# A change to a kernel

A Trainium2 kernel in Tile. Each change is traced through the code before it is run; then its result is given, and at the end why.

## The inputs

From the reference program:

~~~python
D_MODEL = 1024
BATCH = 1
SEQ = 512
DEPTH = 1
GRID_W = 64
CTX_LEN = 256
N_HEADS = 8
N_KV_HEADS = 2
HEAD_DIM = 128
ATTN_DIM = N_HEADS * HEAD_DIM
KV_DIM = N_KV_HEADS * HEAD_DIM
Q_BLOCK = 128
ROPE_THETA = 10000.0
ROPE_AXIS_DIM = HEAD_DIM // 2
SSM_DIM = 512
SSM_GROUP = 16
N_SSM_GROUPS = SSM_DIM // SSM_GROUP
SSM_STATE = 64
N_DIRECTIONS = 2
DT_MIN = 1e-3
DT_MAX = 1e-1
N_BRANCHES = 2
Q_END = ATTN_DIM
K_END = Q_END + KV_DIM
V_END = K_END + KV_DIM
U_END = V_END + SSM_DIM
D_IN = U_END + N_BRANCHES * D_MODEL
D_FF = 2816
CONV_W = 3
N_MOD = 6
EPS = 1e-6
kernel_name = 'hybrid_s5_gqa_convffn_dit_prefix'
~~~

## The kernel

This version passes the check below. Parts that the changes do not touch are left out, as marked.

~~~python
import math
from contextlib import ExitStack
import concourse.bass as bass
import concourse.tile as tile
from concourse import mybir
from concourse._compat import with_exitstack
from concourse.tile_scheduler import get_on_chip_tiles_written_by_instruction
F32 = mybir.dt.float32
F32R = mybir.dt.float32r
I32 = mybir.dt.int32
AF = mybir.ActivationFunctionType
OP = mybir.AluOpType
AX = mybir.AxisListType
D = 1024
KT = 8
L = 512
LC = 256
HEADS = 8
KVH = 2
HD = 128
REP = HEADS // KVH
NKEY = LC + L
NJ = 22
EPS = 1e-6
# ... lines 25 to 31 stand in the diff
WAB_V = ()
WO_V = (1, 3, 5, 7)
MODS_ATT = [[0], [1], [2], [3], [4], [5], [6], [7]]
NP = 7
NPT = 2
QN = 1
NGA = 8
FILL = [[("glu", 2 * i), ("glu", 2 * i + 1)] for i in range(4)] + [[]] * 4
MAGIC = 12582912.0
TWO_PI = 2.0 * math.pi
TWO_PI_LO = 6.283185005187988
PI_LO = 3.1415925025939941
C1 = 6.28125
C2 = 0.0019350051879882812
C3 = TWO_PI - C1 - C2
# ... lines 47 to 56 stand in the diff
    V, A, G, T, S = nc.vector, nc.scalar, nc.gpsimd, nc.tensor, nc.sync
    sb = ctx.enter_context(tc.tile_pool(name="sb", bufs=1))
    phase = ExitStack()
    scr = phase.enter_context(tc.tile_pool(name="ssm", bufs=1))
    def tz(shape, tag, bufs=1, dt=F32):
        return tl(shape, tag, bufs, dt, scr)
    pp = ctx.enter_context(tc.tile_pool(name="pp", bufs=1, space=bass.MemoryType.PSUM))
    def tl(shape, tag, bufs=1, dt=F32, pool=None):
        return (pool or sb).tile([128] + list(shape), dt, tag=tag, name=tag, bufs=bufs)
    def t2(n=512):
        return tl([n], "tg", 4)
    SLOTS = {"x8": 2, "h8": 4, "c8": 2, "y8": 1, "w8": 2, "g12": 2, "k12": 1}
    def k8(tag, shape, dt=F32):
        return tl(shape, tag, SLOTS[tag], dt)
    def rows(tag, dt=F32R, alloc=k8):
        t = [alloc(tag, [4, 512], dt) for _ in range(2)]
        return [t[i // 4][:, i % 4] for i in range(8)]
    def bank(name="ps", tag="a"):
        return pp.tile([128, 512], F32, tag=tag, name=name, bufs=2)
# ... lines 76 to 79 left out
    def table(name):
        i = A.preload_act_table_set(name).ins
        for p in acts["run"]:
            nosync(i, p)
        acts["load"], acts["run"] = i, [i]
    def act(*a, **k):
        i = A.activation(*a, **k).ins
        nosync(i, acts["load"])
        acts["run"].append(i)
    def bank2(name="ps2"):
        return pp.tile([128, 2, 512], F32, tag="s", name=name, bufs=2)
    def f(x):
        return x.bitcast(F32)
    last = [None]
    def mm(ps, l, r, start, stop):
        last[0] = T.matmul(ps, l, r, start=start, stop=stop).ins
    def mm3(ps, l, r, start, stop):
        mm(ps, l[0], r[0], start, False)
        mm(ps, l[1], r[0], False, False)
        mm(ps, l[0], r[1], False, stop)
    def split(src, hi, lo, eng=V):
        A.copy(hi, src)
        eng.tensor_tensor(lo, src, f(hi), op=OP.subtract)
    def weight(src, shape, eng=G, to=None):
        h, l = to or (tl(shape, "wh", 2, F32R), tl(shape, "wl", 2, F32R))
        n, c = (shape[0], shape[1]) if len(shape) > 1 else (1, shape[0])
        step = max(1, 512 // c)
        for i in range(0, n, step):
            m = min(step, n - i)
            pieces = (src, h, l) if len(shape) == 1 else (src[:, i:i + m], h[:, i:i + m], l[:, i:i + m])
            r = tl([m, c] if len(shape) > 1 else [c], "wr", WR)
            S.dma_start(r, pieces[0])
            split(r, pieces[1], pieces[2], eng)
        return h, l
    def ap_of(base, dims, part=None):
        return bass.AP(tensor=base.tensor, offset=base.offset, ap=[base.ap[0]] + dims)
    def in_order():
        seen, last = set(), {}
        for i in list(nc.cur_bb.bb.instructions):
            for t in get_on_chip_tiles_written_by_instruction(i):
                if t.name in seen:
                    continue
                seen.add(t.name)
# ... lines 123 to 126 left out
    pv = tl([PV_N], "pv")
    S.dma_start(pv, io["pv"])
    sp = tz([96], "sp")
    S.dma_start(sp, io["sp"])
    sd = tl([4], "sd")
    cst = tl([CS_N], "cst")
    S.dma_start(cst, io["cst"])
    ident = cst[:, CS_ID:CS_ID + 128]
    ones = tl([128], "ones")
    G.memset(ones, 1.0)
    cc = tl([8], "cc")
    for i, val in enumerate([EPS, 0.5 * math.pi, MAGIC, 1.0, 0.0, 0.0, 1.0]):
        G.memset(cc[:, i:i + 1], val)
    eps, half_pi, magic, pick = cc[:, 0:1], cc[:, 1:2], cc[:, 2:3], cc[:, 3:7]
    wms = {}
    def load_wm():
        k = len(wms)
        if k < KT:
            wms[k] = k8("w8" if k & 2 else "g12", [KT, 256])
            S.dma_start(wms[k], io["wmA"][k])
    x = [None] * 8
    cx = k8("y8", [KT, LC])
    i = 0
    for what in LOADS:
        if what == "x":
            xt = k8("x8", [4, L])
            S.dma_start(xt, io["x"][:, 4 * i:4 * i + 4])
            x[4 * i:4 * i + 4] = [xt[:, j] for j in range(4)]
            i += 1
        elif what == "c":
            S.dma_start(cx, io["ctx"])
            S.dma_start(sd, io["sd"])
        else:
            load_wm()
    table("natural_log_exp_and_others")
    cs = tl([16], "cs")
    cin = pv[:, PV_C:PV_C + 16]
    act(cs, cin, AF.Exp, scale=-1.0)
    V.tensor_scalar(cs, cs, 1.0, None, op0=OP.add)
    V.reciprocal(cs, cs)
    V.tensor_tensor(cs, cs, cin, op=OP.mult)
    cz = tl([KT, 32], "cz")
# ... lines 169 to 174 stand in the diff
            return
        sq = t2(acc.shape[1])
        A.activation(sq, src, AF.Square)
        if i < last:
            V.tensor_tensor(acc, acc, sq, op=OP.add)
        else:
            mm(ps, ones, acc, True, False)
            mm(ps, ones, sq, False, True)
    def rstd_of(ps, n, dst, scale, b):
        act(dst, ps, AF.Ln, scale=scale, bias=b)
# ... lines 185 to 194 stand in the diff
    rs_c = rstd_first(lambda k: cx[:, k], LC)
    sc1b = tl([8], "sc1b")
    V.tensor_scalar(sc1b, pv[:, PV_BMOD + 8:PV_BMOD + 16], 1.0, None, op0=OP.add)
    am = tl([KT, 2], "am")
    shm = tl([KT, 2], "shm")
    hh, hl = rows("h8"), rows("h8")
    ch, cl = k8("c8", [KT, LC], F32R), k8("c8", [KT, LC], F32R)
    def vec_mat(ps, n, terms):
        for j, (l, r) in enumerate(terms):
            c = 32 * (j % 4)
            last[0] = T.matmul(ps[c:c + 32, 0:n], l, r, start=j < 4, stop=j >= len(terms) - 4, tile_position=(0, c)).ins
# ... lines 206 to 212 stand in the diff
        for v in range(2):
            mm(ps[:, 256 + 2 * v:258 + 2 * v], row[:, 128 * v:128 * v + 128], sel, True, True)
        finish(k, ps[:, 256:258], ps[:, 258:260])
    def finish(k, sh, sc):
        V.scalar_tensor_tensor(am[:, k], sc, sc1b[:, k:k + 1],
                               pv[:, PV_N1 + k:PV_N1 + k + 1].to_broadcast([128, 2]), op0=OP.add, op1=OP.mult)
        V.tensor_scalar(shm[:, k], sh, pv[:, PV_BMOD + k:PV_BMOD + k + 1], None, op0=OP.add)
    ul = [bank2("ul") for _ in range(2)]
    uc = [bank("uc", "b") for _ in range(2)]
    sums = mod_sums(0)
    for k in range(KT):
        n = k
        wh, wl = weight(io["wu"][k], [512], V if n in WU_V else G)
        load_wm()
        load_wm()
# ... lines 228 to 460 stand in the diff
        for k in range(KT):
            mm3(ps, (w[0][:, k], w[1][:, k]), (hh[k], hl[k]), k == 0, k == KT - 1)
        return ps
    rc, rsn = tl([512], "rc"), tl([512], "rsn")
    S.dma_start(rc, io["rope"][0])
    S.dma_start(rsn, io["rope"][1])
    def rope(ps, qk, o, t1, t2):
        A.mul(t2, ps, pv[:, PV_QK + qk:PV_QK + qk + 1])
        G.tensor_tensor(o, t2, rc, op=OP.mult)
        for a, b in ((slice(0, 64), slice(64, 128)), (slice(64, 128), slice(0, 64))):
            G.tensor_tensor(t1[a], t2[b], rsn[b], op=OP.mult)
        G.tensor_tensor(o, o, t1, op=OP.add)
    kk = k8("g12", [2, KVH, NKEY], F32R)
    table("natural_log_exp_and_others")
    kh, kl = kk[:, 0], kk[:, 1]
    for g in range(KVH):
        w = weight(io["wk"][g], [KT, 128])
        for n, off in ((LC, 0), (L, LC)):
            ps = bank("kp")[:, :n]
            for k in range(KT):
                mm3(ps, (w[0][:, k], w[1][:, k]), (hh[k], hl[k]) if off else (ch[:, k], cl[:, k]), k == 0, k == KT - 1)
            ss = bank("kss")[:, :n]
            sq = t2()
            A.activation(sq[:, :n], ps, AF.Square)
            mm(ss, ones, sq[:, :n], True, True)
            kr = t2(n)
            if off:
                rope(ps, 1, kr, t2(), t2())
            else:
                A.mul(kr, ps, pv[:, PV_QK + 1:PV_QK + 2])
            rs = sq[:, :n]
            rstd_of(ss, n, rs, 1.0 / HD, eps)
            G.tensor_tensor(kr, kr, rs, op=OP.mult)
# ... lines 494 to 508 stand in the diff
    for j in range(6):
        ps = bank("vp")[:, :256]
        for k in range(KT):
            if j < 2:
                st_ = (ch[:, k, 128 * j:128 * j + 128], cl[:, k, 128 * j:128 * j + 128])
            else:
                st_ = (hh[k][:, 128 * j - 256:128 * j - 128], hl[k][:, 128 * j - 256:128 * j - 128])
            w = wv_[k // 4]
            mm3(ps, st_, (w[0][:, k % 4], w[1][:, k % 4]), k == 0, k == KT - 1)
        split(ps, vh[:, j], vl[:, j])
    ms = rows("x8", F32)
    for i in range(8):
        act(ms[i], proj(io["wgs"], i, "a", V), AF.Tanh, scale=0.5)
    ga = rows("c8", F32)
    def gate_attn(i, eng):
        act(ga[i], proj(io["wga"], i, "a", eng), AF.Tanh, scale=0.5)
# ... lines 525 to 528 left out
    scr = phase.enter_context(tc.tile_pool(name="attn", bufs=1))
    mods = tl([4, KT], "mods")
    def more_mods(i, after):
        v, half = divmod(i, 2)
        ws2 = []
        for w in range(2):
            wm = tz([4, 512], "wmb", 2)
            nosync(S.dma_start(wm, io["wmB"][i, w]).ins, after)
            ws2 += [(cz[:, 4 * w + j], wm[:, j]) for j in range(4)]
        ps = bank("mods", "b")
        vec_mat(ps, 512, ws2)
        row = t2()
        A.copy(row, ps)
        for t in range(4):
            mm(ps[:, t:t + 1], row[:, 128 * t:128 * t + 128], sel[:, 0:1], True, True)
        o = PV_BMOD + 16 + 8 * v + 4 * half
        V.tensor_tensor(mods[:, v, 4 * half:4 * half + 4], ps[:, 0:4], pv[:, o:o + 4], op=OP.add)
    yh, yl = k8("w8", [4, 512], F32R), k8("w8", [4, 512], F32R)
    table("gelu_apprx_tanh_and_others")
    act(y, y, AF.Gelu_apprx_tanh)
    split(y, yh, yl)
    def glu(i):
        w = weight(io["wglu"][i], [4, 256])
        pa, pb = bank("ga"), bank("gb", "b")
        for p, o in ((pa, 0), (pb, 128)):
            for k in range(4):
                mm3(p, (w[0][:, k, o:o + 128], w[1][:, k, o:o + 128]), (yh[:, k], yl[:, k]), k == 0, k == 3)
# ... lines 556 to 562 stand in the diff
        V.tensor_scalar(xv, ss, EPS * HD, None, op0=OP.add)
        V.tensor_scalar(y.bitcast(I32), xv.bitcast(I32), -0.5, float(0x5f3759df), op0=OP.mult, op1=OP.add)
        for _ in range(3):
            V.tensor_tensor(t, y, y, op=OP.mult)
            V.scalar_tensor_tensor(t, t, -0.5, xv, op0=OP.mult, op1=OP.mult)
            V.scalar_tensor_tensor(y, t, 1.5, y, op0=OP.add, op1=OP.mult)
    def query(h):
        ps = proj(io["wq"], h, "b")
        sq = t2()
        A.activation(sq, ps, AF.Square)
        qr = t2()
        rope(ps, 0, qr, t2(), t2())
        qh, ql = tz([512], "qh", 2, F32R), tz([512], "ql", 2, F32R)
        split(qr, qh, ql)
        return qh, ql, sq
    def query_norm(qh, ql, sq):
        ssp = bank("qss")
        for b in range(4):
            mm(ssp[:, b:b + 1], sq[:, 128 * b:128 * b + 128], ones[:, 0:1], True, True)
        rq = tz([4], "rq", 2)
# ... lines 583 to 586 left out
    for h in range(HEADS):
        g = h // REP
        if h % 4 == 0:
            for o, t in zip((ah, al), ("k12", "y8") if h < 4 else ("w8", "w8")):
                t = k8(t, [4, 512], F32R)
                o += [t[:, i] for i in range(4)]
        qh, ql, rq = nxt[h]
        P = [tz([NKEY], "P", NP) for _ in range(4)]
        sm_, nb = tz([4], "sum", 2), tz([4], "nb", 2)
        for b in range(4):
            sc_ = bank2("sc")
            qs = (qh[:, 128 * b:128 * b + 128], ql[:, 128 * b:128 * b + 128])
            mm3(sc_[:, 0], qs, (kh[:, g, 0:512], kl[:, g, 0:512]), True, True)
            mm3(sc_[:, 1, 0:256], qs, (kh[:, g, 512:768], kl[:, g, 512:768]), True, True)
            sv = sc_.rearrange("p a b -> p (a b)")[:, 0:NKEY]
            V.tensor_reduce(nb[:, b:b + 1], sv, axis=AX.X, op=OP.max)
            V.scalar_tensor_tensor(nb[:, b:b + 1], nb[:, b:b + 1], -1.0, rq[:, b:b + 1], op0=OP.mult, op1=OP.mult)
            act(P[b], sv, AF.Exp, scale=rq[:, b:b + 1], bias=nb[:, b:b + 1], accum_out=sm_[:, b:b + 1])
            V.reciprocal(sm_[:, b:b + 1], sm_[:, b:b + 1])
            V.tensor_scalar(P[b], P[b], sm_[:, b:b + 1], None, op0=OP.mult)
        for kind, i in FILL[h]:
            glu(i) if kind == "glu" else gate_attn(i, G)
        if h + 2 < HEADS:
            nxt.append(query(h + 2))
        po = bank("po", "b")
        for j in range(6):
            tps = bank("tps")
            for b in range(4):
                T.transpose(tps[:, 128 * b:128 * b + 128], P[b][:, 128 * j:128 * j + 128], ident)
            pth, ptl = tz([512], "pth", NPT, F32R), tz([512], "ptl", NPT, F32R)
            split(tps, pth, ptl)
            vs = slice(128 * g, 128 * g + 128)
# ... lines 619 to 626 left out
    for i in range(8):
        tg = t2()
        w = weight(io["wab"][i], [KT, 128], V if i in WAB_V else G)
        if i < PAB2:
            if i % 2 == 0:
                pab2 = bank2("pab2")
            ps = pab2[:, i % 2]
        else:
            ps = bank("pab")
        for k in range(KT):
            mm3(ps, (w[0][:, k], w[1][:, k]), (ah[k], al[k]), k == 0, k == KT - 1)
        V.scalar_tensor_tensor(tg, ga[i], 1.0, ps, op0=OP.add, op1=OP.mult)
        V.scalar_tensor_tensor(tg, tg, 2.0, ms[i], op0=OP.mult, op1=OP.add)
        split(tg, mh[i], ml[i])
    g1q, a2 = tl([KT], "g1q"), tl([KT], "a2")
    V.tensor_scalar(g1q, g1, 0.25, None, op0=OP.mult)
    V.scalar_tensor_tensor(a2, sc2, 1.0, pv[:, PV_N2:PV_N2 + 8], op0=OP.add, op1=OP.mult)
# ... lines 644 to 663 left out
    fh, fl = rows("t8", alloc=t8), rows("t8", alloc=t8)
# ... lines 665 to 677 left out
    def norm2(c):
        rstd_of(sps[:, c], 256, rs2[:, c], 1.0 / D, eps)
        for k in range(KT):
            t = t2(256)
            V.scalar_tensor_tensor(t, x1[k][:, c], a2[:, k:k + 1], rs2[:, c], op0=OP.mult, op1=OP.mult)
            acts["run"].append(A.activation(fh[k][:, c], t, AF.Identity, bias=sh2[:, k:k + 1]).ins)
            V.scalar_tensor_tensor(fl[k][:, c], t, sh2[:, k:k + 1], f(fh[k][:, c]), op0=OP.add, op1=OP.subtract)
# ... lines 685 to 688 left out
    table("silu_and_others")
    acth, actl = [], []
    for tag, n in (("w8", 4), ("c8", 4), ("h8", 4), ("h8", 4), ("g12", 6)):
        for o in (acth, actl):
            t = k8(tag, [n, 512], F32R)
            o += [t[:, i] for i in range(n)]
    for j in range(NJ):
        zs = []
        ws2 = [weight(io["wup"][j, half], [KT, 128]) for half in range(2)]
        if j < 2:
            both = bank2("up2")
            for c in halves:
                for half, w in enumerate(ws2):
                    for k in range(KT):
                        mm3(both[:, half, c], (w[0][:, k], w[1][:, k]), (fh[k][:, c], fl[k][:, c]), k == 0, k == KT - 1)
        for half, w in enumerate(ws2):
            if j < 2:
                ps = both[:, half]
            else:
                ps = bank("up")
                for k in range(KT):
                    mm3(ps, (w[0][:, k], w[1][:, k]), (fh[k], fl[k]), k == 0, k == KT - 1)
            i = half * NJ + j
            cw = [pv[:, PV_CW + 44 * t + i:PV_CW + 44 * t + i + 1] for t in range(3)]
            z = tz([512], "zc", 4)
            A.activation(z, ps, AF.Identity, scale=cw[1], bias=pv[:, PV_CB + i:PV_CB + i + 1])
            V.scalar_tensor_tensor(z[:, 1:512], ps[:, 0:511], cw[0], z[:, 1:512], op0=OP.mult, op1=OP.add)
            V.scalar_tensor_tensor(z[:, 0:511], ps[:, 1:512], cw[2], z[:, 0:511], op0=OP.mult, op1=OP.add)
            zs.append(z)
        sg = t2()
        act(sg, zs[1], AF.Silu)
        G.tensor_tensor(sg, sg, zs[0], op=OP.mult)
        split(sg, acth[j], actl[j])
    fps = bank("fn", "b")
    accs = tz([512], "accs")
    table("natural_log_exp_and_others")
    rsf = t2()
    for i in range(8):
        ws2 = []
        for q in range(3):
            n = (8, 8, 6)[q]
            if i == 7 and q != 1:
                both = [t8("t8", [16, 128], F32R) for _ in range(2)]
            to = None if i < 7 else [b[:, 8 * (q % 2):8 * (q % 2) + n] for b in both]
            w = weight(io["wdn"][i][:, 8 * q:8 * q + n], [n, 128], G, to)
            ws2 += [(w[0][:, k], w[1][:, k]) for k in range(n)]
            if i < 7:
                if q == 0:
                    ps = bank("down")
                for j in range(8 * q, 8 * q + n):
                    mm3(ps, ws2[j], (acth[j], actl[j]), j == 0, j == NJ - 1)
        for c in [slice(0, 512)] if i < 7 else halves:
            if i == 7:
                ps = bank("down")
                for j in range(NJ):
                    mm3(ps[:, c], ws2[j], (acth[j][:, c], actl[j][:, c]), j == 0, j == NJ - 1)
            V.scalar_tensor_tensor(x1[i][:, c], ps[:, c], g2[:, i:i + 1], x1[i][:, c], op0=OP.mult, op1=OP.add)
            sum_squares(accs[:, c], x1[i][:, c], i, 7, fps[:, c])
            A.mul(x1[i][:, c], x1[i][:, c], pv[:, PV_FN + i:PV_FN + i + 1])
            if i == 7:
                rstd_of(fps[:, c], 256, rsf[:, c], 1.0 / D, eps)
                for q in range(8):
                    (G if q % 3 == 1 else V).tensor_tensor(x1[q][:, c], x1[q][:, c], rsf[:, c], op=OP.mult)
                    if q % 2:
                        S.dma_start(out[:, q - 1:q + 1, c], xts[q // 4][:, q % 4 - 1:q % 4 + 1, c])
    in_order()
def _layout(i):
    import numpy as np
    def cols(a):
        return a.reshape(-1, 128).T
    a = {k: np.asarray(v) for k, v in i.items()}
# ... lines 760 to 766 stand in the diff
    io["pv"] = np.concatenate([
        cols(a["b_mod"][0]), cols(a["norm1_w"][0]), cols(a["norm2_w"][0]), cols(a["final_norm_w"]),
        np.stack([qn[perm], kn[perm]], 1), cond,
        np.concatenate([cols(a["conv_w"][0, t]) for t in range(3)], 1), cols(a["conv_b"][0])], 1)
# ... lines 771 to 777 stand in the diff
    bl = lambda re, im: np.stack([re, im], 1).reshape(128, 2, 4, 8, -1).transpose(2, 0, 1, 3, 4)
# ... lines 779 to 796 stand in the diff
    c_, s_ = np.cos(an), np.sin(an)
    io["rope"] = np.stack([np.concatenate([c_, c_], 0), np.concatenate([s_, -s_], 0)]).astype(dt)
    wm = a["w_mod"][0].reshape(8, 128, 6, 8, 128)
    io["wmA"] = wm[:, :, 0:2].transpose(3, 1, 0, 2, 4).reshape(8, 128, 8, 256)
    io["wmB"] = wm[:, :, 2:].reshape(2, 4, 128, 8, 512).transpose(3, 0, 2, 1, 4)
    w = a["w_in"][0]
    q, k, v, u, gs = w[:, :1024], w[:, 1024:1280], w[:, 1280:1536], w[:, 1536:2048], w[:, 2048:]
    def tiles(m, n=128):
        return m.reshape(m.shape[0] // 128, 128, m.shape[1] // n, n).transpose(2, 1, 0, 3)
    io["wq"] = tiles(q.reshape(D, HEADS, HD)[:, :, perm].reshape(D, -1))
    io["wk"] = tiles(k.reshape(D, KVH, HD)[:, :, perm].reshape(D, -1))
    io["wv"] = v.reshape(2, 4, 128, 256).transpose(0, 2, 1, 3)
# ... lines 809 to 816 stand in the diff
def kernel(**inputs):
    import numpy as np
    import concourse.bacc as _bacc
    from concourse.bass_utils import run_bass_kernel_spmd as _run
    arrays = _layout(inputs)
    nc = _bacc.Bacc("TRN2", target_bir_lowering=False, num_devices=1, dynamic_dma_scratch_size=1024)
    io = {n: nc.dram_tensor(n, v.shape, mybir.dt.from_np(v.dtype), kind="ExternalInput").ap() for n, v in arrays.items()}
    out = nc.dram_tensor("out", (128, KT, L), F32, kind="ExternalOutput").ap()
    with tile.TileContext(nc, schedule_with_timeline_sim=True) as tc:
        hybrid_layer_kernel(tc, io, out)
    r = _run(nc, [arrays], core_ids=[0])
    got = np.asarray(r.results[0]["out"])
    return np.ascontiguousarray(got.transpose(1, 0, 2).reshape(D, L).T)[None]
~~~

## The check

Each version is built for the chip and then run in the instruction-level simulator with its race detector on. The run must end, and the outputs must be finite and agree with the reference within bounds. A version can fail by a data race, a semaphore race, a deadlock, NaN or inf, wrong values, a read of memory that it has not written, or a refusal by the build. The simulator fills memory that was never written with NaN and refuses most reads of bytes that still belong to an earlier tile. Tile gives a tile its slot at its first write; tiles of one tag take their slots in the order in which the code first writes them, while other ready work may be reordered; a deadlock over slots is found when the kernel is built.

## Change 1, to the kernel above

~~~diff
--- before.py
+++ after.py
@@ -25,7 +25,6 @@
 WR = 3
 LOADS = "xxcww"
 WU_V = ()
-DISC_V = 0
 PO2 = 2
 PO3 = 0
 PAB2 = 2
@@ -47,10 +46,13 @@
 PV_BMOD, PV_N1, PV_N2, PV_FN = 0, 48, 56, 64
 PV_QK, PV_C, PV_CW, PV_CB = 72, 74, 90, 222
 PV_N = 266
-CS_ID, CS_KA, CS_KB = 0, 128, 128 + 104
-CS_E = 128 + 104 + 128
-CS_N = CS_E + 32
-SEC = 208
+CS_ID, CS_KA, CS_KB = 0, 128, 128 + 48
+CS_E = 128 + 48 + 128
+CS_D = CS_E + 2
+CS_N = CS_D + 16
+TC = 8
+NC = (L + LC) // TC
+NL = L // TC
 @with_exitstack
 def hybrid_layer_kernel(ctx: ExitStack, tc: tile.TileContext, io, out):
     nc = tc.nc
@@ -169,6 +171,98 @@
     G.memset(cz, 0.0)
     V.tensor_copy(cz[:, :, 0:2], cs.rearrange("p (k m) -> p k m", m=2))
     sel = cst[:, CS_E:CS_E + 2]
+    zt = tz([20, 32], "zt")
+    zn = []
+    def sm(name):
+        zn.append(name)
+        return zt[:, len(zn) - 1]
+    def tt(o, a, b, op, eng=V):
+        eng.tensor_tensor(o, a, b, op=op)
+    lr, li, ld = sp[:, 0:32], sp[:, 32:64], sp[:, 64:96]
+    dtt, ldt, mag, rho, ang = sm("dt"), sm("ldt"), sm("mag"), ld, sm("ang")
+    act(dtt, ld, AF.Exp)
+    tt(ldt, lr, dtt, OP.mult)
+    act(mag, ldt, AF.Exp)
+    act(rho, ldt, AF.Exp, scale=float(TC))
+    tt(ang, li, dtt, OP.mult)
+    def wrap(a, r, n):
+        V.tensor_scalar(n, a, 1.0 / TWO_PI, MAGIC, op0=OP.mult, op1=OP.add)
+        V.tensor_scalar(n, n, MAGIC, None, op0=OP.subtract)
+        V.scalar_tensor_tensor(r, n, -C1, a, op0=OP.mult, op1=OP.add)
+        V.scalar_tensor_tensor(r, n, -C2, r, op0=OP.mult, op1=OP.add)
+        V.scalar_tensor_tensor(r, n, -C3, r, op0=OP.mult, op1=OP.add)
+    z1, z2, ang8 = sm("n"), sm("n2"), sm("a8")
+    r1, r8 = sm("r1"), sm("r8")
+    wrap(ang, r1, z1)
+    V.tensor_scalar(r1, r1, PI_LO, -PI_LO, op0=OP.min, op1=OP.max)
+    table("silu_and_others")
+    sn, co, ab = sm("sn"), sm("co"), sm("ab")
+    act(sn, r1, AF.Sin)
+    A.activation(ab, r1, AF.Abs)
+    act(co, ab, AF.Sin, scale=-1.0, bias=half_pi)
+    V.tensor_scalar(ang8, ang, float(TC), None, op0=OP.mult)
+    wrap(ang8, r8, z2)
+    fr, fhi, flo = sm("fr"), sm("fhi"), sm("flo")
+    V.tensor_scalar(fr, r8, 1.0 / TWO_PI, None, op0=OP.mult)
+    V.tensor_scalar(fhi, fr, 192.0, None, op0=OP.add)
+    V.tensor_scalar(fhi, fhi, 192.0, None, op0=OP.subtract)
+    tt(flo, fr, fhi, OP.subtract)
+    pw = tz([8, 2, 32], "tab", 2)
+    pf = tz([8, 2, 32], "tab", 2)
+    tt(pw[:, 0, 0], mag, co, OP.mult)
+    tt(pw[:, 0, 1], mag, sn, OP.mult)
+    def cmul(o, a, b, n):
+        c1, c2 = tz([8, 32], "bb", 2)[:, 0:n], tz([8, 32], "bb", 2)[:, 0:n]
+        br, bi = (b[:, None, i].to_broadcast([128, n, 32]) for i in range(2))
+        tt(c1, a[:, :, 0], br, OP.mult)
+        tt(c2, a[:, :, 1], bi, OP.mult)
+        tt(o[:, :, 0], c1, c2, OP.subtract)
+        tt(c1, a[:, :, 0], bi, OP.mult)
+        tt(c2, a[:, :, 1], br, OP.mult)
+        tt(o[:, :, 1], c1, c2, OP.add)
+    cmul(pw[:, 1:2], pw[:, 0:1], pw[:, 0], 1)
+    cmul(pw[:, 2:4], pw[:, 0:2], pw[:, 1], 2)
+    cmul(pw[:, 4:8], pw[:, 0:4], pw[:, 3], 4)
+    den, nr, c1, c2 = sm("den"), sm("nr"), sm("c1"), sm("c2")
+    tt(c1, lr, lr, OP.mult)
+    tt(c2, li, li, OP.mult)
+    tt(den, c1, c2, OP.add)
+    V.reciprocal(den, den)
+    V.tensor_scalar(nr, pw[:, 0, 0], 1.0, None, op0=OP.subtract)
+    ni = pw[:, 0, 1]
+    tt(c1, nr, lr, OP.mult)
+    tt(c2, ni, li, OP.mult)
+    tt(c1, c1, c2, OP.add)
+    tt(pf[:, 0, 0], c1, den, OP.mult)
+    tt(c1, ni, lr, OP.mult)
+    tt(c2, nr, li, OP.mult)
+    tt(c1, c1, c2, OP.subtract)
+    tt(pf[:, 0, 1], c1, den, OP.mult)
+    cmul(pf[:, 1:8], pw[:, 0:7], pf[:, 0], 7)
+    ws, hs = tz([2, 32, 8], "ws"), tz([2, 32, 8], "hs")
+    for o, i, up in ((ws, pf, 0), (hs, pw, 0)):
+        iv = i.rearrange("p e r (c d) -> p d r c e", d=2)
+        ov = o.rearrange("p r (c d) e -> p d r c e", d=2)
+        A.copy(ov[:, 0], iv[:, 0])
+        A.copy(ov[:, 1], iv[:, 1, :, :, ::-1])
+    ka = cst[:, CS_KA:CS_KA + 48].rearrange("p (c a) -> p c a", c=8)
+    kb = cst[:, CS_KB:CS_KB + 128].rearrange("p (c a) -> p c a", c=8)
+    wa, wb = tz([32, 6], "wa"), tz([32, 16], "wb")
+    for kk, w, n in ((ka, wa, 6), (kb, wb, 16)):
+        def by_s(t):
+            return t.rearrange("p (s c) a -> p s (c a)", s=4)
+        kx = kk.rearrange("p c a -> p (c a)")[:, None].to_broadcast([128, 4, 8 * n])
+        fh = fhi[:, :, None].to_broadcast([128, 32, n])
+        fl = flo[:, :, None].to_broadcast([128, 32, n])
+        ta, tq = tz([32, n], "p", 3), tz([32, n], "p", 3)
+        A.copy(by_s(ta), kx)
+        tt(tq, ta, fl, OP.mult)
+        tt(ta, ta, fh, OP.mult)
+        tt(w, ta, tq, OP.add)
+        V.tensor_scalar(tq, ta, MAGIC, None, op0=OP.add)
+        V.tensor_scalar(tq, tq, MAGIC, None, op0=OP.subtract)
+        tt(w, w, tq, OP.subtract)
+    table("natural_log_exp_and_others")
     def sum_squares(acc, src, i, last, ps):
         if i == 0:
             A.activation(acc, src, AF.Square)
@@ -185,10 +279,10 @@
         act(dst, dst, AF.Exp, scale=-0.5)
     def rstd_first(src, n):
         ps = bank("n1", "b")[:, :n]
-        acc = tz([n], "ts", 2)
+        acc = tz([n], "p", 3)
         for k in range(KT):
             sum_squares(acc, src(k), k, KT - 1, ps)
-        rs = tz([n], "st", 2)
+        rs = tz([n], "rs" if n == L else "rsc")
         rstd_of(ps, n, rs, 1.0 / D, eps)
         return rs
     rs_x = rstd_first(lambda k: x[k], L)
@@ -206,7 +300,7 @@
     def mod_sums(k):
         ps = bank("mod")
         vec_mat(ps, 256, [(cz[:, j], wms[k][:, j]) for j in range(KT)])
-        row = tz([256], "row", 2)
+        row = tz([256], "bb", 2)
         V.tensor_copy(row, ps[:, 0:256])
         return ps, row
     def mod_turn(k, ps, row):
@@ -228,233 +322,154 @@
         turning, sums = sums, mod_sums(k + 1) if k + 1 < KT else None
         mod_turn(k, *turning)
         for src, rs, hi, lo, m in ((x[k], rs_x, hh[k], hl[k], 0), (cx[:, k], rs_c, ch[:, k], cl[:, k], 1)):
-            V.tensor_tensor(src, src, rs, op=OP.mult)
-            A.activation(hi, src, AF.Identity, scale=am[:, k, m:m + 1], bias=shm[:, k, m:m + 1])
-            A.activation(src, src, AF.Identity, scale=am[:, k, m:m + 1], bias=shm[:, k, m:m + 1])
-            V.tensor_tensor(lo, src, f(hi), op=OP.subtract)
+            V.scalar_tensor_tensor(src, src, am[:, k, m:m + 1], rs, op0=OP.mult, op1=OP.mult)
+            A.activation(hi, src, AF.Identity, bias=shm[:, k, m:m + 1])
+            V.scalar_tensor_tensor(lo, src, shm[:, k, m:m + 1], f(hi), op0=OP.add, op1=OP.subtract)
         for s in range(4):
             sl = slice(128 * s, 128 * s + 128)
             w = (wh[:, sl], wl[:, sl])
             mm3(ul[s // 2][:, s % 2], w, (hh[k], hl[k]), n == 0, n == KT - 1)
             mm3(uc[s // 2][:, 256 * (s % 2):256 * (s % 2) + 256], w, (ch[:, k], cl[:, k]),
                 n == 0 and s % 2 == 0, n == KT - 1 and s % 2 == 1)
-    u = tl([16, 192], "k12")
+    us_ = []
     dram = ctx.enter_context(tc.tile_pool(name="dram", bufs=1, space=bass.MemoryType.DRAM))
     for s in range(4):
-        us = tz([4, 192], "p", 2)
-        A.copy(us[:, :, 0:64], uc[s // 2][:, 256 * (s % 2):256 * (s % 2) + 256].rearrange("p (t c) -> p t c", t=4))
-        A.copy(us[:, :, 64:192], ul[s // 2][:, s % 2].rearrange("p (c t) -> p t c", t=4))
-        ud = dram.tile([128, 4, 192], F32, tag="ud", name="ud", bufs=4)
+        us = k8("g12", [TC, NC + NL])
+        lat = ul[s // 2][:, s % 2].rearrange("p (c t) -> p t c", t=TC)[:, ::-1]
+        A.copy(us[:, :, NL:NC], uc[s // 2][:, 256 * (s % 2):256 * (s % 2) + 256].rearrange("p (t c) -> p t c", t=TC))
+        A.copy(us[:, :, 0:NL], lat)
+        V.tensor_copy(us[:, :, NC:NC + NL], lat)
+        ud = dram.tile([128, TC, NC + NL], F32, tag="ud", name="ud", bufs=4)
         S.dma_start(ud, us)
-        for t in range(4):
-            S.dma_start(u[32 * t:32 * t + 32, 4 * s:4 * s + 4], ud[:, t].rearrange("(k p) c -> p k c", k=4))
-    zt = tz([20, 32], "tab", 2)
-    zn = []
-    def sm(name):
-        zn.append(name)
-        return zt[:, len(zn) - 1]
-    def tt(o, a, b, op, eng=V):
-        eng.tensor_tensor(o, a, b, op=op)
-    lr, li, ld = sp[:, 0:32], sp[:, 32:64], sp[:, 64:96]
-    dtt, ldt, mag, rho, ang = sm("dt"), sm("ldt"), sm("mag"), ld, sm("ang")
-    act(dtt, ld, AF.Exp)
-    tt(ldt, lr, dtt, OP.mult)
-    act(mag, ldt, AF.Exp)
-    act(rho, ldt, AF.Exp, scale=4.0)
-    tt(ang, li, dtt, OP.mult)
-    def wrap(a, r, n):
-        V.tensor_scalar(n, a, 1.0 / TWO_PI, MAGIC, op0=OP.mult, op1=OP.add)
-        V.tensor_scalar(n, n, MAGIC, None, op0=OP.subtract)
-        V.scalar_tensor_tensor(r, n, -C1, a, op0=OP.mult, op1=OP.add)
-        V.scalar_tensor_tensor(r, n, -C2, r, op0=OP.mult, op1=OP.add)
-        V.scalar_tensor_tensor(r, n, -C3, r, op0=OP.mult, op1=OP.add)
-    z1, z2, ang4 = sm("n"), sm("n2"), sm("a4")
-    r1, r4 = sm("r1"), sm("r4")
-    wrap(ang, r1, z1)
-    V.tensor_scalar(r1, r1, PI_LO, -PI_LO, op0=OP.min, op1=OP.max)
-    V.tensor_scalar(ang4, ang, 4.0, None, op0=OP.mult)
-    wrap(ang4, r4, z2)
-    fr, fhi, flo = sm("fr"), sm("fhi"), sm("flo")
-    V.tensor_scalar(fr, r4, 1.0 / TWO_PI, None, op0=OP.mult)
-    V.tensor_scalar(fhi, fr, 192.0, None, op0=OP.add)
-    V.tensor_scalar(fhi, fhi, 192.0, None, op0=OP.subtract)
-    tt(flo, fr, fhi, OP.subtract)
-    table("silu_and_others")
-    sn, co, ab = sm("sn"), sm("co"), sm("ab")
-    act(sn, r1, AF.Sin)
-    A.activation(ab, r1, AF.Abs)
-    act(co, ab, AF.Sin, scale=-1.0, bias=half_pi)
-    hs = tz([5, 2, 32], "hs")
-    ws = tz([4, 2, 32], "ws")
-    tt(hs[:, 1, 0], mag, co, OP.mult)
-    tt(hs[:, 1, 1], mag, sn, OP.mult)
-    c1, c2 = sm("c1"), sm("c2")
-    DE = V if DISC_V else G
-    def cmul(o, a, b):
-        tt(c1, a[:, 0], b[:, 0], OP.mult, DE)
-        tt(c2, a[:, 1], b[:, 1], OP.mult, DE)
-        tt(o[:, 0], c1, c2, OP.subtract, DE)
-        tt(c1, a[:, 0], b[:, 1], OP.mult, DE)
-        tt(c2, a[:, 1], b[:, 0], OP.mult, DE)
-        tt(o[:, 1], c1, c2, OP.add, DE)
-    cmul(hs[:, 2], hs[:, 1], hs[:, 1])
-    cmul(hs[:, 3], hs[:, 2], hs[:, 1])
-    cmul(hs[:, 4], hs[:, 2], hs[:, 2])
-    den, nr = sm("den"), sm("nr")
-    tt(c1, lr, lr, OP.mult, DE)
-    tt(c2, li, li, OP.mult, DE)
-    tt(den, c1, c2, OP.add, DE)
-    V.reciprocal(den, den)
-    V.tensor_scalar(nr, hs[:, 1, 0], 1.0, None, op0=OP.subtract)
-    ni = hs[:, 1, 1]
-    tt(c1, nr, lr, OP.mult, DE)
-    tt(c2, ni, li, OP.mult, DE)
-    tt(c1, c1, c2, OP.add, DE)
-    tt(ws[:, 0, 0], c1, den, OP.mult, DE)
-    tt(c1, ni, lr, OP.mult, DE)
-    tt(c2, nr, li, OP.mult, DE)
-    tt(c1, c1, c2, OP.subtract, DE)
-    tt(ws[:, 0, 1], c1, den, OP.mult, DE)
-    for e in range(1, 4):
-        cmul(ws[:, e], ws[:, 0], hs[:, e])
-    ka = cst[:, CS_KA:CS_KA + 104].rearrange("p (c a) -> p c a", c=8)
-    kb = cst[:, CS_KB:CS_KB + 128].rearrange("p (c a) -> p c a", c=8)
-    wa, wb = tz([32, 13], "wa"), tz([32, 16], "wb")
-    for s in range(4):
-        for kk, w, n in ((ka, wa, 13), (kb, wb, 16)):
-            fh = fhi[:, 8 * s:8 * s + 8, None].to_broadcast([128, 8, n])
-            fl = flo[:, 8 * s:8 * s + 8, None].to_broadcast([128, 8, n])
-            o = w[:, 8 * s:8 * s + 8]
-            ta, tq = tz([8, n], "pw1"), tz([8, n], "pw2")
-            tt(ta, kk, fh, OP.mult, G)
-            V.tensor_scalar(tq, ta, MAGIC, None, op0=OP.add)
-            V.tensor_scalar(tq, tq, MAGIC, None, op0=OP.subtract)
-            tt(ta, ta, tq, OP.subtract, G)
-            tt(tq, kk, fl, OP.mult, G)
-            tt(o, ta, tq, OP.add, G)
-    wpad, hpad = k8("w8", [2, 2, 4, 128]), k8("w8", [2, 2, 4, 128])
+        us_.append(ud)
+    def s5_u(s):
+        u = tz([8, NC + NL], "u", 2)
+        for t in range(TC):
+            S.dma_start(u[16 * t:16 * t + 16], us_[s][:, t].rearrange("(j q) c -> q j c", j=8))
+        return u
+    y = k8("y8", [4, 512])
+    wpad = tz([2, 8, 2, 16], "wpad")
     G.memset(wpad, 0.0)
-    G.memset(hpad, 0.0)
-    y = k8("y8", [4, 512])
     blocks, tabs = {}, {}
-    def padded(src, scal, cols, pad, slot):
-        sre = scal[:, 0, cols]
-        sim = scal[:, 1, cols]
-        p1, p2 = tz([2, 8, 16], "pw1"), tz([2, 8, 16], "pw2")
-        for p, sc_ in ((p1, sre), (p2, sim)):
-            tt(p, src, sc_[:, None, :, None].to_broadcast([128, 2, 8, 16]), OP.mult, G)
-        s0, s1 = slot
+    def built(o, src, scal, s):
+        def by(a):
+            return scal[:, a, 8 * s:8 * s + 8, :, None].to_broadcast([128, 8, 8, 16])
+        b = [src[:, a, :, None, :].to_broadcast([128, 8, 8, 16]) for a in range(2)]
+        ov = [o[:, a].rearrange("p k (r q) -> p k r q", r=8) for a in range(2)]
+        for a in range(2):
+            t = tz([8, 8, 16], "t", 2)
+            tt(ov[a], b[0], by(a), OP.mult)
+            tt(t, b[1], by(1 - a), OP.mult)
+            tt(ov[a], ov[a], t, OP.add if a else OP.subtract)
+    def s5_build(s):
+        bb, cb_ = tz([2, 8, 16], "bb", 2), tz([2, 8, 16], "bb", 2)
+        S.dma_start(bb, io["sb"][s])
+        S.dma_start(cb_, io["sc"][s])
+        W, H = k8("k12", [2, 8, 128]), k8("w8", [2, 8, 128])
+        built(W, bb, ws, s)
         for g in range(2):
             pa = slice(64 * g, 64 * g + 64)
             for ri in range(2):
-                b0 = pad[pa, ri, 0, 0, s0 * 32 + g * 16:]
-                o = ap_of(b0, [[512 + (s1 - s0) * 32, 2], [128, 4], [1, 16]])
-                a_, b_ = p1[pa, ri], p2[pa, 1 - ri]
-                tt(o, a_.rearrange("p (d k) q -> p d k q", d=2), b_.rearrange("p (d k) q -> p d k q", d=2),
-                   OP.add if ri else OP.subtract)
-    def s5_in(s):
-        cols = slice(8 * s, 8 * s + 8)
-        bb, cb_, cp = tz([2, 8, 16], "bb"), tz([2, 8, 16], "cb"), tz([2, 8, 32], "cp")
-        S.dma_start(bb, io["sb"][s])
-        S.dma_start(cb_, io["sc"][s])
-        S.dma_start(cp, io["scp"][s])
-        for e in range(4):
-            padded(bb, ws[:, e], cols, wpad, (3 - e, e))
-        cn = tz([8, 32], "pw1")
-        V.tensor_scalar(cn, cp[:, 1], -1.0, None, op0=OP.mult)
+                src = ap_of(W[pa, ri, 0, 0:], [[256, 4], [128 + 112, 2], [1, 16]])
+                dst = ap_of(wpad[pa, ri, 0, g, 0:], [[64, 4], [32, 2], [1, 16]])
+                A.activation(dst, src, AF.Copy, scale=-1.0 if ri else 1.0)
+        built(H, cb_, hs, s)
         kps = bank("kps", "b")
-        for d in range(2):
-            for ri, c in enumerate((cp[:, 0], cn)):
+        for o, n, terms in ((0, 112, [(H[:, ri], 16, ri, 1) for ri in range(2)]),
+                            (112, 16, [(cb_[:, ri], 0, ri, d) for d in range(2) for ri in range(2)]),
+                            (128, 112, [(H[:, ri], 0, ri, 0) for ri in range(2)])):
+            for i, (m, c, ri, d) in enumerate(terms):
                 for k in range(4):
-                    T.matmul(kps[32 * k:32 * k + 32, 128 * d:128 * d + 128], c[:, d * 4 + k], wpad[:, ri, d, k],
-                             start=ri == 0, stop=ri == 1, tile_position=(0, 32 * k))
-        lags = tz([8, 32], "pw2")
-        for o, i, n in ((0, 0, 3), (3, 4, 4), (7, 3, 1)):
-            V.transpose(lags[:, o:o + n].rearrange("p l q -> p (l q)"), kps[:, 32 * i:32 * i + 32 * n])
-        V.tensor_tensor(lags[:, 3], lags[:, 3], lags[:, 7], op=OP.add)
-        V.scalar_tensor_tensor(lags[:, 3], cst[:, CS_E:CS_E + 32], sd[:, s:s + 1], lags[:, 3], op0=OP.mult, op1=OP.add)
-        tp = tz([4, 4, 32], "tp")
-        for k in range(4):
-            for t in range(4):
-                z = lags[32 * k:32 * k + 32, t:t + 4][:, ::-1]
-                if (t + k) % 2:
-                    A.copy(tp[32 * t:32 * t + 32, k], z)
-                else:
-                    V.tensor_copy(tp[32 * t:32 * t + 32, k], z)
-        blocks[s] = cb_, tp
-    def s5_out(s):
-        cols = slice(8 * s, 8 * s + 8)
-        for e in range(1, 5):
-            padded(blocks[s][0], hs[:, e], cols, hpad, (e - 1, 4 - e))
-    def turn(pair):
-        s, k = divmod(pair, 4)
-        cp2 = slice(8 * s + k, 8 * s + 8, 4)
-        wv, wq = tz([2, 13, 16], "wv"), tz([2, SEC], "wq")
-        tt(wv, wa[:, cp2, :, None].to_broadcast([128, 2, 13, 16]),
-           wb[:, cp2, None, :].to_broadcast([128, 2, 13, 16]), OP.add, G)
-        wv = wv.rearrange("p c a b -> p c (a b)")
+                    T.matmul(kps[32 * k:32 * k + 32, o:o + n], wpad[:, ri, 2 * k + d].rearrange("p g q -> p (g q)"),
+                             m[:, 2 * k + d, c:c + n], start=i == 0, stop=i == len(terms) - 1, tile_position=(0, 32 * k))
+        lg = tz([240], "lg")
+        A.copy(lg, kps[:, 0:240])
+        V.scalar_tensor_tensor(lg[:, 112:128], cst[:, CS_D:CS_D + 16], sd[:, s:s + 1], lg[:, 112:128], op0=OP.mult, op1=OP.add)
+        ldr = dram.tile([128, 240], F32, tag="ldr", name="ldr", bufs=4)
+        S.dma_start(ldr, lg)
+        tp = tz([8, 128], "tp")
+        for r in range(TC):
+            S.dma_start(tp[16 * r:16 * r + 16], ldr[:, 16 * r:16 * r + 128].rearrange("(j q) l -> q j l", j=8))
+        blocks[s] = W, H, tp, s5_u(s)
+    def turn(n):
+        c = slice(4 * n, 4 * n + 4)
+        wv, wq = tz([4, 6, 16], "t", 2), tz([4 * NC], "t", 2)
+        tt(wv, wa[:, c, :, None].to_broadcast([128, 4, 6, 16]), wb[:, c, None, :].to_broadcast([128, 4, 6, 16]), OP.add)
+        wv = wv.rearrange("p c a b -> p (c a b)")
         A.activation(wq, wv, AF.Identity, bias=magic)
         V.scalar_tensor_tensor(wv, wq, MAGIC, wv, op0=OP.subtract, op1=OP.subtract)
         A.activation(wq, wv, AF.Abs)
-        tab = tz([2, 420], "tab", 2)
-        tv = tab[:, :, 0:2 * SEC].rearrange("p c (d n) -> p c d n", d=2)
-        act(tv[:, 0], wq, AF.Sin, scale=-TWO_PI_LO, bias=half_pi)
-        act(tv[:, 1], wv, AF.Sin, scale=-TWO_PI_LO)
-        tabs[pair] = tv, tab.rearrange("p c (d n) -> p c d n", d=2)
-    def s5_pair(pair, yps):
-        s, k = divmod(pair, 4)
-        tv, tout = tabs.pop(pair)
-        tp = blocks[s][1]
-        gps = bank("gps", "b")
-        for d in range(2):
+        tab = tz([2, 4 * NC], "tab", 2)
+        act(tab[:, 0], wq, AF.Sin, scale=-TWO_PI_LO, bias=half_pi)
+        act(tab[:, 1], wv, AF.Sin, scale=-TWO_PI_LO)
+        tabs[n] = tab
+    def s5_drive(s, h):
+        W, H, tp, u = blocks[s]
+        gp = bank2("gp")
+        for k2 in range(2):
+            k = 2 * h + k2
+            gps = bank("gps", "b")
+            for d in range(2):
+                for ri in range(2):
+                    i = 2 * d + ri
+                    T.transpose(gps[:, 128 * i:128 * i + 128], W[:, ri, 2 * k + d], ident)
+            gt = tz([4, 128], "gt", 2)
+            A.copy(gt, gps.rearrange("p (i n) -> p i n", i=4))
+            for d in range(2):
+                c = slice(0, NC) if d else slice(NL, NL + NC)
+                o = NC * (2 * k2 + d)
+                for ri in range(2):
+                    for g in range(2):
+                        T.matmul(gp[64 * g:64 * g + 64, ri, o:o + NC], gt[:, 2 * d + ri, 64 * g:64 * g + 64],
+                                 u[:, 2 * k + g, c], start=True, stop=True, tile_position=(0, 64 * g))
+        return gp[:, :, 0:4 * NC]
+    def s5_half(s, h, gv, y2):
+        W, H, tp, u = blocks[s]
+        tab = tabs.pop(2 * s + h)
+        p1, p2, z = (tz([2, 4 * NC], "p", 3) for _ in range(3))
+        tt(p1, gv, tab[:, None, 0].to_broadcast([128, 2, 4 * NC]), OP.mult)
+        tt(p2, gv, tab[:, None, 1].to_broadcast([128, 2, 4 * NC]), OP.mult)
+        tt(p1[:, 0], p1[:, 0], p2[:, 1], OP.add)
+        tt(p1[:, 1], p2[:, 0], p1[:, 1], OP.subtract)
+        for i in range(4):
+            c = 8 * s + 4 * h + i
+            o = slice(NC * i, NC * i + NC)
             for ri in range(2):
-                i = 2 * d + ri
-                T.transpose(gps[:, 128 * i:128 * i + 128], wpad[:, ri, d, k], ident)
-        gt = tz([4, 128], "gt", 2)
-        A.copy(gt, gps.rearrange("p (i n) -> p i n", i=4))
-        gp = bank2("gp")
-        for d in range(2):
-            for ri in range(2):
-                i = 2 * d + ri
-                mm(gp[:, d, 192 * ri:192 * ri + 192], gt[:, i], u[:, pair], True, True)
-        gv = gp[:, :, 0:384].rearrange("p d (r n) -> p d r n", r=2)
-        p1, p2 = tz([2, 2, 192], "p", 2), tz([2, 2, 192], "p", 2)
-        cosb = tv[:, 0, :, None, 0:192].to_broadcast([128, 2, 2, 192])
-        sinb = tv[:, 1, :, None, 0:192].to_broadcast([128, 2, 2, 192])
-        tt(p1, gv, cosb, OP.mult)
-        tt(p2, gv, sinb, OP.mult)
-        tt(p1[:, :, 0], p1[:, :, 0], p2[:, :, 1], OP.add)
-        tt(p1[:, :, 1], p2[:, :, 0], p1[:, :, 1], OP.subtract)
-        st = tz([768], "st", 2)
-        sv = [ap_of(st[:, 322 * d:], [[192, 2], [1, 254]]) for d in range(2)]
-        for ri in range(2):
-            c0 = 8 * s + k
-            V.tensor_tensor_scan(sv[0][:, ri, 0:192], rho[:, c0:c0 + 1].to_broadcast([128, 192]), p1[:, 0, ri], 0.0,
-                                 op0=OP.mult, op1=OP.add)
-            c0 += 4
-            V.tensor_tensor_scan(sv[1][:, ri, 253:189:-1], rho[:, c0:c0 + 1].to_broadcast([128, 64]),
-                                 p1[:, 1, ri, 63::-1], 0.0, op0=OP.mult, op1=OP.add)
-            V.tensor_tensor_scan(sv[1][:, ri, 189:61:-1], rho[:, c0:c0 + 1].to_broadcast([128, 128]),
-                                 p1[:, 1, ri, 191:63:-1], sv[1][:, ri, 190:191], op0=OP.mult, op1=OP.add)
-        q1, q2 = (tz([2, 2, 128], "ts", 2) for _ in range(2))
-        sv = ap_of(st[:, 63:], [[322, 2], [192, 2], [1, 128]])
-        e1, e2 = (V, V) if pair >= 14 else (G, V if pair % 2 else G)
-        tt(q1, sv, tout[:, 0, :, None, 63:191].to_broadcast([128, 2, 2, 128]), OP.mult, e1)
-        tt(q2, sv, tout[:, 1, :, None, 63:191].to_broadcast([128, 2, 2, 128]), OP.mult, e1)
-        tt(q1[:, :, 0], q1[:, :, 0], q2[:, :, 1], OP.add, e2)
-        tt(q1[:, :, 1], q1[:, :, 1], q2[:, :, 0], OP.subtract, e2)
-        o = yps[:, 128 * k:128 * k + 128]
-        mm(o, tp[:, k], u[:, pair, 64:192], True, False)
-        for d in range(2):
-            for ri in range(2):
-                mm(o, hpad[:, ri, d, k], q1[:, d, ri], False, d + ri == 2)
-    def s5_end(s, yps):
-        for t in range(4):
-            A.copy(y[32 * s:32 * s + 32, :, t::4], yps[32 * t:32 * t + 32].rearrange("p (k c) -> p k c", k=4))
-    s5_in(0)
+                zi, pi = z[:, ri, o], p1[:, ri, o]
+                if i % 2:
+                    zi, pi = zi[:, ::-1], pi[:, ::-1]
+                V.tensor_tensor_scan(zi, rho[:, c:c + 1].to_broadcast([128, NC]), pi, 0.0, op0=OP.mult, op1=OP.add)
+        q1, q2 = (t2().rearrange("p (r k c) -> p r k c", r=2, k=4) for _ in range(2))
+        zv = z.rearrange("p r (k d c) -> p d r k c", d=2, c=NC)
+        tv = tab.rearrange("p r (k d c) -> p d r k c", d=2, c=NC)
+        for j, q in enumerate((q1, q2)):
+            qv = q.rearrange("p r (k d) c -> p d r k c", d=2)
+            for d in range(2):
+                c = slice(1, 1 + NL) if d else slice(NC - NL - 1, NC - 1)
+                tt(qv[:, d], zv[:, d, :, :, c], tv[:, d, j, None, :, c].to_broadcast([128, 2, 2, NL]), OP.mult)
+        tt(q1[:, 0], q1[:, 0], q2[:, 1], OP.add)
+        tt(q1[:, 1], q1[:, 1], q2[:, 0], OP.subtract)
+        for k2 in range(2):
+            k = 2 * h + k2
+            o = slice(NL * k, NL * k + NL)
+            for g in range(2):
+                mm(y2[:, g, o], tp[:, 2 * k + g], u[:, 2 * k + g, NC:NC + NL], True, False)
+            for d in range(2):
+                for ri in range(2):
+                    for g in range(2):
+                        pa = slice(64 * g, 64 * g + 64)
+                        T.matmul(y2[:, g, o], H[pa, ri, 2 * k + d], q1[pa, ri, 2 * k2 + d], start=False,
+                                 stop=d + ri == 2, tile_position=(64 * g, 0))
+    def s5_end(s, y2):
+        ys = t2()
+        A.copy(ys.rearrange("p (k g c) -> p g k c", k=4, g=2), y2[:, :, 0:4 * NL].rearrange("p g (k c) -> p g k c", k=4))
+        yd = dram.tile([128, 8, NL], F32, tag="yd", name="yd", bufs=4)
+        S.dma_start(yd, ys.rearrange("p (j c) -> p j c", j=8))
+        for t in range(TC):
+            S.dma_start(y[:, s, NL * t:NL * t + NL], yd[16 * t:16 * t + 16].rearrange("p j c -> j p c"))
+    s5_build(0)
     turn(0)
     turn(1)
-    s5_out(0)
     def proj(src, i, tag="a", eng=G):
         w = weight(src[i], [KT, 128], eng)
         ps = bank("proj", tag)
@@ -494,15 +509,16 @@
             split(kr, kh[:, g, off:off + n], kl[:, g, off:off + n])
     table("silu_and_others")
     for s in range(4):
-        yps = bank("yps", "b")
-        for k in range(4):
-            s5_pair(4 * s + k, yps)
-            if 4 * s + k + 2 < 16:
-                turn(4 * s + k + 2)
-        s5_end(s, yps)
+        y2 = bank2("y2")
+        s5_half(s, 0, s5_drive(s, 0), y2)
+        gv = s5_drive(s, 1)
         if s < 3:
-            s5_in(s + 1)
-            s5_out(s + 1)
+            turn(2 * s + 2)
+            s5_build(s + 1)
+        s5_half(s, 1, gv, y2)
+        s5_end(s, y2)
+        if s < 3:
+            turn(2 * s + 3)
     wv_ = [weight(io["wv"][i], [4, 256]) for i in range(2)]
     vv = k8("g12", [2, 6, 256], F32R)
     vh, vl = vv[:, 0], vv[:, 1]
@@ -556,7 +572,8 @@
         tb = t2()
         act(tb, pb, AF.Tanh, scale=0.5)
         V.scalar_tensor_tensor(tb, tb, 1.0, pa, op0=OP.add, op1=OP.mult)
-        V.scalar_tensor_tensor(ms[i], ms[i], 1.0, tb, op0=OP.add, op1=OP.mult)
+        mv, tv = ms[i].rearrange("p (c t) -> p t c", t=TC), tb.rearrange("p (t c) -> p t c", t=TC)
+        V.scalar_tensor_tensor(mv, mv, 1.0, tv, op0=OP.add, op1=OP.mult)
     table("exp_and_others")
     def newton_rsqrt(ss, y):
         xv, t = tz([4], "nx", 2), tz([4], "nt", 2)
@@ -760,7 +777,7 @@
     dt = a["x"].dtype
     io = {}
     io["x"] = a["x"][0].T.reshape(8, 128, L).transpose(1, 0, 2)
-    io["ctx"] = a["ctx"][0].reshape(64, 4, D).transpose(2, 1, 0).reshape(8, 128, LC).transpose(1, 0, 2)
+    io["ctx"] = a["ctx"][0].reshape(32, 8, D)[:, ::-1].transpose(2, 1, 0).reshape(8, 128, LC).transpose(1, 0, 2)
     perm = np.concatenate([np.arange(0, HD, 2), np.arange(1, HD, 2)])
     qn, kn = a["q_norm_w"][0], a["k_norm_w"][0]
     cond = np.stack([cols(a["c"][0]), cols(a["c_ctx"])], 2).reshape(128, 16)
@@ -771,7 +788,7 @@
     def pairs(v):
         v = v.reshape(2, 4, 4, 2, 64, *v.shape[3:])
         r = tuple(range(5, v.ndim))
-        return v.transpose(3, 4, 1, 0, 2, *r).reshape(128, 32, *v.shape[5:])
+        return v.transpose(3, 4, 1, 2, 0, *r).reshape(128, 32, *v.shape[5:])
     full = lambda v: np.broadcast_to(v[:, :, None], (2, 32, 64))
     io["sp"] = np.concatenate([pairs(a["ssm_lambda_re"][0]), pairs(a["ssm_lambda_im"][0]),
                                pairs(full(a["ssm_log_dt"][0]))], 1)
@@ -779,18 +796,13 @@
     io["sb"] = bl(pairs(a["ssm_b_re"][0]), pairs(a["ssm_b_im"][0]))
     cre, cim = (pairs(a[n][0].transpose(0, 1, 3, 2)) for n in ("ssm_c_re", "ssm_c_im"))
     io["sc"] = bl(cre, cim)
-    def pad(v):
-        o = np.zeros((128, 32, 2, 16), dt)
-        o[:64, :, 0], o[64:, :, 1] = v[:64], v[64:]
-        return o.reshape(128, 32, 32)
-    io["scp"] = bl(pad(cre), pad(cim))
-    io["sd"] = a["ssm_d"][0].reshape(4, 4, 32).transpose(1, 2, 0).reshape(128, 4)
-    fwd_a, bwd_a = list(range(13)), [3, 2, 1, 0, 11, 10, 9, 8, 7, 6, 5, 4, 3]
-    ka = np.array([fwd_a] * 4 + [bwd_a] * 4, dt) * 16
-    kb = np.array([list(range(16))] * 4 + [list(range(15, -1, -1))] * 4, dt)
-    io["cst"] = np.concatenate([np.eye(128, dtype=dt), np.broadcast_to(ka.reshape(1, -1), (128, 104)),
+    io["sd"] = a["ssm_d"][0].reshape(4, 128).T
+    up_a, up_b = np.arange(6), np.arange(16)
+    ka = np.array([up_a, up_a[::-1]] * 4, dt) * 16
+    kb = np.array([up_b, up_b[::-1]] * 4, dt)
+    io["cst"] = np.concatenate([np.eye(128, dtype=dt), np.broadcast_to(ka.reshape(1, -1), (128, 48)),
                                 np.broadcast_to(kb.reshape(1, -1), (128, 128)),
-                                np.tile(np.eye(32, dtype=dt), (4, 1))], 1)
+                                np.tile(np.eye(32, dtype=dt)[:, :2], (4, 1)), np.tile(np.eye(16, dtype=dt), (8, 1))], 1)
     rows, colp = np.divmod(np.arange(L), 64)
     inv = (np.float32(10000.0) ** (-np.arange(0, 64, 2, dtype=np.float32) / np.float32(64))).astype(np.float32)
     an = np.concatenate([rows.astype(np.float32)[None] * inv[:, None], colp.astype(np.float32)[None] * inv[:, None]], 0)
@@ -809,8 +821,8 @@
     io["wu"] = u.reshape(8, 128, 512)
     io["wga"], io["wgs"] = tiles(gs[:, :D]), tiles(gs[:, D:])
     io["wab"], io["wo"] = tiles(a["w_attn_br"][0]), tiles(a["w_out"][0])
-    wg = a["w_glu"][0].reshape(4, 4, 32, 2, 8, 128)
-    io["wglu"] = wg.transpose(4, 0, 2, 1, 3, 5).reshape(8, 128, 4, 256)
+    wg = a["w_glu"][0].reshape(4, 128, 2, 8, 128)
+    io["wglu"] = wg.transpose(3, 1, 0, 2, 4).reshape(8, 128, 4, 256)
     io["wup"] = tiles(a["w_up"][0]).reshape(2, NJ, 128, 8, 128).transpose(1, 0, 2, 3, 4)
     io["wdn"] = tiles(a["w_down"][0])
     return {k: np.ascontiguousarray(v) for k, v in io.items()}
~~~

### Trace

**Step 1. Hunks in order.**
- Constants: `DISC_V` and `SEC` go; `TC = 8`, `NC = 96`, `NL = 64` arrive; `cst` becomes 322 columns.
- Prelude: discretisation moves before the norm, with tags `zt`, `tab`, `bb`, `ws`, `hs`, `wa`, `wb`, `p`. ACT tables go silu, then natural_log.
- `rstd_first`: tags `p`, `rs`, `rsc`. `mod_sums`: `row` takes tag `bb`.
- Main hunk: new norm affine, `us` in `g12`, `u` by DRAM, W in `k12`, H in `w8`, `wpad`, `kps`, `lg`, `ldr`, `tp`; `gp` and `y2` in PSUM tag `s`.
- Loop: `s5_build(s + 1)` sits between drive and half.
- `glu`: `ms` is viewed in (t c) order. Layout: ctx, pairs, sd, cst and wglu are reordered.

**Step 2. Constants and layout.** The pieces 128+48+128+2+16 make 322 = `CS_N`, with `CS_E` 304 and `CS_D` 306. The concatenation has the same order and widths. `pairs` transposes to (g, n, s, k, d), so a column is 8s+2k+d and a partition 64g+n. `sel` still holds columns 0 and 1 of the tiled identity.

**Step 3. Powers.** `pw[0]` is A. The `cmul` calls give A², then A³ and A⁴, then A⁵ to A⁸; no output range overlaps an input. `pf[0]` is (A−1)/λ and `pf[e]` is A^e times it. `zt` has 20 rows; the `sm` calls number 19. `rho` overwrites `ld` after `dtt` has read it. `c1` and `c2` in `bb` are written before each read.

**Step 4. Time order.** The ctx layout reverses t, and `lat` uses `[:, ::-1]`, so row block t holds time 7−t. Forward needs A^t and backward A^(7−t); `ov[:, 1]` is copied from `iv[..., ::-1]`, which supplies it. `hs` keeps natural output time: A^(r+1) forward, A^(8−r) backward. The ctx permutation reaches keys and values through the same `ch`, and no rope is applied to ctx, so attention is unchanged.

**Step 5. Lag kernel.** `tp` row block r, output block ro reads block r+ro of `lg`, which is lag r+ro−7. Block 7 (column 112) takes `cb_` for both directions plus the diagonal. Block 8 takes H forward r=0, A¹. Block 0 takes H backward from column 16, r=1, A⁷. All agree. `wpad` takes W at step 240 = 128+112, which lands on r=0 for d=0 and r=7 for d=1, the A⁰ terms; the imaginary part is negated. The last window ends at 112+128 = 240, the width of `lg`.

**Step 6. PSUM bits.** In `kps`, for each column range all terms run before the next range starts. The Trainium skill's PSUM page says a starting matmul clears bits of the whole bank on its quadrants but not data, so finished ranges survive. In `y2`, g selects the bank; for k2=0 the full matmul starts, four accumulations follow, then k2=1 starts at another 64 columns. Only one group is open per bank. Are two row tiles in one bank? `tile_position=(64 * g, 0)` goes with `y2[:, g, o]`: row tile 0 to bank 0, row tile 64 to bank 1. That question is settled by the index g.

**Step 7. Drive and scan.** `gp` offsets reach 96·3+96 = 384 of 512. Forward reads columns 64:160 (ctx 32, latent 64), backward 0:96 scanned reversed (ctx reversed, then latent). The phase table is 16a+b forward and 95 minus that backward. The output needs the previous chunk: forward slice 31:95, backward 1:65; both bounds are right. The signs: p1 holds (re, −im), and q1 returns (re, −im), so H times q1 gives the real part.

**Step 8. Phase precision.** `tt(w, ta, tq, OP.add)` now precedes the subtraction of the integer. The product is at most about 40, so the rounding is about 2e-6 of a turn. That is small.

**Step 9. Slots.** Can `tp`, one buffer, deadlock? `s5_build(s+1)` writes tp(s+1) in the code before `s5_half(s, 1)` reads tp(s). The release of tp(s) waits on all its readers; these need q1, H, u and y2, none of which waits on tp(s+1). The half may be scheduled ahead, so there is no cycle. W(s+1) in `k12` waits on the transposes of `gv = s5_drive(s, 1)`, which stand earlier. H has two `w8` slots and u two, enough for s and s+1. Tag `s` runs gp0, y2, gp1: gp1 takes gp0's slot after p1 and p2. `tab`: turn(2) follows the pop of 0. `p`: three per half. No cycle is seen.

**Step 10. ACT table.** `turn(0)` and `turn(1)` issue `AF.Sin` while the last printed `table(...)` is natural_log; the removed silu load stood before them. Does Sin run on the wrong table? The Trainium skill's ScalarE page says a compiler pass normally inserts a load before an activation that needs one, though a missing function gives wrong results without a fault. The printed lines leave a cost at least, and some risk.

**Step 11. Space.** The ssm pool in bytes: sp 384, zt 2560, tab 6144, bb 2048, ws and hs 4096, wa 768, wb 2048, p 9216, rs and rsc 3072, u 10240, wpad 2048, t 8192, lg 960, tp 4096, gt 4096: 59968. Printed `sb` tags: slots 122880 (k12 at 8192 on the printed lines), wh/wl 16384, wr 6144, tg 8192, rope 4096, the rest about 5400: near 163000. Together near 223000, against 224 KiB less the 1024-byte scratch, 228352. The old attention phase, with k12 at 12288, came to about the same. It fits on the printed tags; the left-out lines prevent an exact total.

**Step 12. DMA shapes and y.** `u[16 * t:16 * t + 16]` is [16, 8, 160] on both sides. For y the destination `y[:, s, NL * t:NL * t + NL]` is [128, 64] and the source `"p j c -> j p c"` is [8, 16, 64]. The counts match at 8192 and the row order j·16+q is the channel order; whether the builder wants equal ranks is not stated. The skill's DMA page describes the two sides' dims split differently, which favours acceptance. All 8 DMAs fill y[:, s]. Then y is in (t c) order; `glu` reads `tb` as t, c and writes `ms` as "(c t) -> t c", which restores natural order. wglu rows are now (s, p), matching.

**Step 13. Norm and operands.** `src` becomes x·am·rs; `hi` adds the shift, and `lo` is src+shift−hi: the same values. Tensor patterns have at most three free dims. No VectorE op takes two PSUM inputs, and the H, q1 pair starts on the same partition.

**Step 14. Weighing.** No certain fault was found. The remaining risks are the rank mismatch of the y DMA (a refusal), the Sin table (wrong values), and space. The riskiest new access is tp(s+1) over tp(s), closed by the release that depends on all of tp(s)'s readers. The forecast is a pass.

Verdict before the run: it passes the check (chance of passing: 71 in 100).

### Result

The version passed the check.

## Why change 1 passed

A near version deadlocked:

~~~text
DeadlockException: Deadlock detected!
Tile k12_1093 (needed by I-1096, InstTensorTensor from kernel.py::180) is waiting for a slot of tag 'k12' (without tag= or offset=, a tile's tag is its name) of pool 'sb' (bufs=1); all of that tag's slots are held by k12_726.
Tile bb_1350 (needed by I-1352, InstDMACopy from kernel.py::366) is waiting for a slot of tag 'bb' (without tag= or offset=, a tile's tag is its name) of pool 'ssm' (bufs=2); all of that tag's slots are held by bb_1089, bb_1090.
[cut]
~~~

From that version to this one:

~~~diff
--- before.py
+++ after.py
@@ -404,7 +404,6 @@
         act(tab[:, 1], wv, AF.Sin, scale=-TWO_PI_LO)
         tabs[n] = tab
-    def s5_half(s, h, y2):
+    def s5_drive(s, h):
         W, H, tp, u = blocks[s]
-        tab = tabs.pop(2 * s + h)
         gp = bank2("gp")
         for k2 in range(2):
@@ -424,5 +423,8 @@
                         T.matmul(gp[64 * g:64 * g + 64, ri, o:o + NC], gt[:, 2 * d + ri, 64 * g:64 * g + 64],
                                  u[:, 2 * k + g, c], start=True, stop=True, tile_position=(0, 64 * g))
-        gv = gp[:, :, 0:4 * NC]
+        return gp[:, :, 0:4 * NC]
+    def s5_half(s, h, gv, y2):
+        W, H, tp, u = blocks[s]
+        tab = tabs.pop(2 * s + h)
         p1, p2, z = (tz([2, 4 * NC], "p", 3) for _ in range(3))
         tt(p1, gv, tab[:, None, 0].to_broadcast([128, 2, 4 * NC]), OP.mult)
@@ -509,9 +511,10 @@
     for s in range(4):
         y2 = bank2("y2")
-        s5_half(s, 0, y2)
+        s5_half(s, 0, s5_drive(s, 0), y2)
+        gv = s5_drive(s, 1)
         if s < 3:
             turn(2 * s + 2)
             s5_build(s + 1)
-        s5_half(s, 1, y2)
+        s5_half(s, 1, gv, y2)
         s5_end(s, y2)
         if s < 3:
~~~

The riskiest place is W, the tile of `W, H = k8("k12", [2, 8, 128]), k8("w8", [2, 8, 128])`, because `"k12": 1` gives it one slot. The next W can be written only after every reader of the current one. Those readers are `built` itself and `ap_of(W[...])` in the same build, and the transposes of `W[:, ri, 2 * k + d]`. Here `gv = s5_drive(s, 1)` puts the last transposes ahead of `s5_build(s + 1)`, so nothing in that build stands before them.

The near version transposed inside `s5_half(s, 1, y2)`, after the build. Its message names the slot: `k12_1093` waits while `k12_726` holds it. The other side of the cycle is not named. Likely it is tag `b`: those transposes write `gps`, whose first write comes after that of `kps` of the build, and `kps` needs `wpad` and H, with `wpad` filled from the new W. So the old W is not released and the new one is not written. `bb_1350` follows: `bb_1089` and `bb_1090`, likely the inputs of the stuck build, are never released.

The deciding rule, that tiles of one tag are first written in code order, is the check's statement; the message shows the wait.

The trace in hindsight. The forecast was right. Step 9 decided it: it puts the release of W at the transposes of `gv = s5_drive(s, 1)`, "which stand earlier". It did not name the `b` order of `kps` and `gps` that would close the cycle. Step 11 has a figure wrong: the rest of the printed `sb` tags comes to about 4400 bytes, not 5400, which leaves its conclusion as it was. The recount gives 19 rows of `zt`, 322 columns of `cst`, 59968 bytes for the ssm pool and, on the printed lines, 122880 for the slots. Step 11 rested on left-out lines for its total, and step 12 left equal DMA ranks open; the pass settles that both build. Step 10, Sin after the natural_log table, is settled for the simulator only; on the chip, not run.

To carry over. When a build for the next round is moved ahead of work on the current one, find for each one-slot tag the last reader of the old tile, and check that this reader needs no tile whose tag the build writes first.
